# A change to a kernel

A Trainium2 kernel in Tile for eight cores. Each change is traced through the code before it is run; then its result is given, and at the end why.

## The inputs

From the reference program:

~~~python
D_MODEL = 1024
BATCH = 1
SEQ = 256
DEPTH = 2
CHUNK = 64
Q_BLOCK = 128
HEAD_DIM = 64
FOX_HEADS = 6
SB_HEADS = 6
FOX_WIDTH = FOX_HEADS * HEAD_DIM
SB_WIDTH = SB_HEADS * HEAD_DIM
MIX_WIDTH = D_MODEL
SSM_WIDTH = MIX_WIDTH - FOX_WIDTH - SB_WIDTH
SSM_GROUP = 16
SSM_GROUPS = SSM_WIDTH // SSM_GROUP
SSM_STATE = 64
D_FF = 3584
N_EXPERTS = 8
TOP_K = 2
N_DENSE_LAYERS = (DEPTH + 1) // 2
N_MOE_LAYERS = DEPTH // 2
EPS = 1e-6
PROJ_SIZES = (
    FOX_WIDTH, FOX_WIDTH, FOX_WIDTH, FOX_HEADS,
    SB_WIDTH, SB_WIDTH, SB_WIDTH,
    SSM_WIDTH,
)
PROJ_WIDTH = sum(PROJ_SIZES)
PROJ_SPLITS = [int(v) for v in np.cumsum(PROJ_SIZES)[:-1]]
kernel_name = "hybrid_fox_stickbreak_s5_moe_trunk"
~~~

## The kernel

This version passes the check below.

~~~python
import numpy as np
import ml_dtypes
from concourse import mybir
import concourse.bass as bass
BF = mybir.dt.bfloat16
F32 = mybir.dt.float32
HF = mybir.dt.float16
I32 = mybir.dt.int32
ACT = mybir.ActivationFunctionType
ALU = mybir.AluOpType
AX = mybir.AxisListType
G8 = [list(range(8))]
AXES = ("core_a", "core_b", "hbm")
NEG = -1.0e30
EPS = 1e-6
CAP = 128
NA, NB = 10, 3
BUD0 = (5.2, 6.0)
BUD1 = (5.2, 7.0)
BUD_FFN = 15.0
BUD_A2A = 4.4
BUD_H1 = 9.5
BUD_MOE = 3.2
PRE, PRE_C = 3, 88
TIERS = (56, 64, 72, 80, 88, 96, 104, 112, 120, 128)
ARM_ENGINES = [mybir.EngineType.PE, mybir.EngineType.Activation, mybir.EngineType.DVE, mybir.EngineType.SP]
SET6 = "natural_log_exp_and_others"
PI2 = 6.283185307179586
def input_shard_spec():
    return {
        "x": (None, AXES, None),
        "dense_w_gate": (None, None, AXES),
        "dense_w_up": (None, None, AXES),
        "dense_w_down": (None, AXES, None),
        "ssm_a_re": (None, AXES, None),
        "ssm_a_im": (None, AXES, None),
        "ssm_log_dt": (None, AXES),
        "ssm_b_re": (None, AXES, None, None),
        "ssm_b_im": (None, AXES, None, None),
        "ssm_c_re": (None, AXES, None, None),
        "ssm_c_im": (None, AXES, None, None),
        "ssm_d": (None, AXES),
        "moe_w_gate": (None, AXES, None, None),
        "moe_w_up": (None, AXES, None, None),
        "moe_w_down": (None, AXES, None, None),
    }
def _consts():
    p = np.arange(128)[:, None]
    f = np.arange(128)[None, :]
    one = np.ones((128, 128))
    parts = {
        "ident": (p == f) * 1.0,
        "meanD": one / 1024.0,
        "tri": (p <= f) * 1.0,
        "ones": one,
        "ntri": (p >= f) * -8.0,
        "nones": one * -8.0,
        "maskF": np.where(f <= p, 0.0, NEG),
        "maskS": np.where(p < f, 0.0, NEG),
        "blk64": (p // 64 == f // 64) / 64.0,
        "blk16": (p // 16 == f // 16) / 16.0,
        "stri": (p < f) * 1.0,
        "sumT": ((f < 64) & (f // 32 == (f % 32) // 16) & (f % 16 == p % 16)) * 1.0,
        "cmask": ((p // 64 == f // 16) & (f < 32)) * 1.0,
    }
    names = list(parts)
    cb = np.concatenate([parts[n] for n in names], axis=1).astype(ml_dtypes.bfloat16)
    return names, cb
def kernel(tc, ins, outs):
    nc = tc.nc
    GP, SY = nc.gpsimd, nc.sync
    info_ns = mybir.DependencyInfo(mybir.DependencyClass.NoSync, mybir.DependencyReason.DATA)
    info_sync = mybir.DependencyInfo(mybir.DependencyClass.Sync, mybir.DependencyReason.DATA)
    in_order = [False]
    def order(later, earlier):
        tc.add_manual_dep(later.ins, earlier.ins.name, info_ns, reason="order")
        return later
    class InOrder:
        def __init__(self, engine):
            self.engine, self.last = engine, None
        def __getattr__(self, name):
            f = getattr(self.engine, name)
            def call(*args, **kw):
                op = f(*args, **kw)
                if in_order[0]:
                    if self.last is not None:
                        order(op, self.last)
                    self.last = op
                return op
            return call
    V, S, PE = InOrder(nc.vector), InOrder(nc.scalar), InOrder(nc.tensor)
    def keep_order(on):
        in_order[0] = on
        for e in (V, S, PE):
            e.last = None
    pid = SY.partition_id()
    vpid = nc.vector.partition_id()
    S.preload_act_table_set(SET6)
    def tt(out, a, b, op, eng=None):
        return (eng or V).tensor_tensor(out, a, b, op)
    def ts(out, a, s1, s2, op0, op1=None, eng=None):
        if op1 is None:
            return (eng or V).tensor_scalar(out, a, s1, None, op0)
        return (eng or V).tensor_scalar(out, a, s1, s2, op0, op1)
    def stt(out, a, s, b, op0, op1):
        return V.scalar_tensor_tensor(out, a, s, b, op0, op1)
    def mm(out, lhsT, rhs, start, stop):
        return PE.matmul(out, lhsT=lhsT, rhs=rhs, start=start, stop=stop, skip_group_check=True)
    def exchange(dst, src, **pat):
        with tc.collective(replica_groups=G8, shared_outs=[dst], sems=1) as cc:
            (recv,) = cc.sems
            inc = cc.remote_dma_broadcast_einops(dst, src, remote_sem=recv, **pat)
            cc.wait_inc(recv, inc, acquire=[dst])
    names, cb_np = _consts()
    cb_d = nc.inline_tensor(cb_np, name="cb_d")
    eye_d = nc.inline_tensor(np.eye(8, dtype=np.float32), name="eye_d")
    cpool_cm = tc.sbuf_pool(name="cpool", bufs=1)
    cp = cpool_cm.__enter__()
    wpool_cm = tc.sbuf_pool(name="wpool", bufs=1)
    wp = wpool_cm.__enter__()
    mpool_cm = tc.sbuf_pool(name="mpool", bufs=1)
    mp = mpool_cm.__enter__()
    ps_cm = tc.psum_pool(name="ps", bufs=1)
    ps = ps_cm.__enter__()
    def bank(i, shape, dt, name):
        return ps.tile(shape, dt, tag=f"b{i}", name=name)
    x_loc = cp.tile([32, 1024], BF, name="x_loc")
    S.dma_start(out=x_loc[:], in_=ins["x"][0])
    rowA = cp.tile([16, 128], BF, name="rowA")
    rowS = cp.tile([6, 128], BF, name="rowS")
    rowC = cp.tile([6, 128], BF, name="rowC")
    rowB = cp.tile([24, 128], BF, name="rowB")
    cb = cp.tile([128, 128 * len(names)], BF, name="cb")
    S.dma_start(out=cb[:, 0:256], in_=cb_d[:, 0:256])
    S.dma_start(out=rowA[:], in_=ins["attn_norm"].rearrange("l (k p) -> (l k) p", p=128))
    V.memset(rowC[:], 0.0)
    id16 = cp.tile([128, 128], HF, name="id16")
    GP.tensor_copy(id16[:], cb[:, 0:128])
    K = {n: cb[:, i * 128:(i + 1) * 128] for i, n in enumerate(names)}
    triones = cb[:, names.index("tri") * 128:(names.index("tri") + 2) * 128]
    iof = cp.tile([128, 256], F32, name="iof")
    GP.iota(iof[:], [[1, 256]], base=0, channel_multiplier=0, allow_small_or_imprecise_dtypes=True)
    onehot = cp.tile([128, 8], F32, name="onehot")
    one32 = cp.tile([33, 1], F32, name="one32")
    V.memset(one32[:], 1.0)
    epsc = cp.tile([128, 1], F32, name="epsc")
    V.memset(epsc[:], EPS)
    epsb = cp.tile([128, 1], F32, name="epsb")
    V.memset(epsb[0:64], 0.0)
    V.memset(epsb[64:128], EPS)
    NCH = 7
    def chunk_src(kind, c):
        if kind == "d":
            return ins["moe_w_down"][0, 0].rearrange("(b p) d -> p b d", p=128)[:, c * 4:(c + 1) * 4, :]
        w = ins["moe_w_gate" if kind == "g" else "moe_w_up"]
        return w[0, 0].rearrange("(k p) f -> p k f", p=128)[:, :, c * 512:(c + 1) * 512]
    def chunk_tile(pool, kind, c, tag=None):
        shape = [128, 4, 1024] if kind == "d" else [128, 8, 512]
        return pool.tile(shape, BF, name=f"ch_{kind}{c}", tag=tag or f"ch_{kind}{c}")
    chunks = {}
    corder = []
    for c in range(NCH):
        corder += [("g", c), ("u", c)]
    corder += [("d", c) for c in range(NCH)]
    gate_on = {}
    hd6 = pid % 6
    l0_cm = tc.tile_pool(name="l0", bufs=1, side="right")
    l0 = l0_cm.__enter__()
    def load_win(l, pool, dma):
        win = pool.tile([128, 8, 417], BF, name=f"win{l}")
        src = ins["w_in"][l].rearrange("(k p) c -> p k c", p=128)
        def uf():
            dma(win[:, :, 384:416], src[:, :, bass.ds(pid * 32 + 2310, 32)])
            dma(win[:, :, 416:417], src[:, :, bass.ds(hd6 + 1152, 1)])
        def qkv(ms=range(3), dma=dma):
            for m in ms:
                for i in range(2):
                    dma(win[:, :, 128 * m + 64 * i:128 * m + 64 * i + 64], src[:, :, bass.ds(hd6 * 64 + (1158 * i + 384 * m), 64)])
        return win, uf, qkv
    def sdma(out, in_):
        SY.dma_start(out=out, in_=in_)
    win0, ld_uf, ld_qkv = load_win(0, l0, sdma)
    sbw = cp.tile([128, 2, 2, 16], BF, name="sbw")
    scw = cp.tile([32, 2, 2, 2, 64], BF, name="scw")
    dsk = cp.tile([32, 2], BF, name="dsk")
    bfor = cp.tile([128, 12], BF, name="bfor")
    wglu_raw = cp.tile([128, 2, 2, 256], BF, name="wglu_raw")
    wglu = cp.tile([128, 2, 2, 256], BF, name="wglu")
    SY.dma_start(out=rowS[0:2, :], in_=ins["ssm_a_re"].rearrange("l g n -> l (g n)"))
    SY.dma_start(out=rowS[2:4, :], in_=ins["ssm_a_im"].rearrange("l g n -> l (g n)"))
    SY.dma_start(out=rowS[4:6, :].rearrange("l (g n) -> l g n", g=2), in_=ins["ssm_log_dt"][:, :].unsqueeze(2).broadcast_to([2, 2, 64]))
    ld_uf()
    ld_qkv([0])
    sdma(sbw[:, :, 0, :], ins["ssm_b_re"].rearrange("l g n c -> (g n) l c"))
    sdma(sbw[:, :, 1, :], ins["ssm_b_im"].rearrange("l g n c -> (g n) l c"))
    def mid_params():
        for i, nm in enumerate(("ssm_c_re", "ssm_c_im")):
            for r in range(2):
                sdma(scw[:, :, i, r, :], ins[nm].rearrange("l g c n -> (g c) l n"))
        sdma(dsk[:], ins["ssm_d"].rearrange("l c -> c l"))
    def first_params():
        sdma(rowC[0:2, 0:64], ins["fox_q_norm"][:, :])
        sdma(rowC[2:4, 0:64], ins["fox_k_norm"][:, :])
        sdma(onehot[:], eye_d[bass.ds(pid, 1), :].broadcast_to([128, 8]))
        sdma(bfor[:], ins["b_forget"].rearrange("l h -> (l h)").unsqueeze(0).broadcast_to([128, 12]))
        sdma(cb[:, 256:], cb_d[:, 256:])
        sdma(rowC[4:6, :].rearrange("l (i d) -> l i d", i=2), ins["out_norm"][:, 0:768].rearrange("l (i c) -> l i c", i=2)[:, :, bass.ds(hd6 * 64, 64)])
    def late_params():
        sdma(rowB[0:16, :], ins["ffn_norm"].rearrange("l (k p) -> (l k) p", p=128))
        for l in range(2):
            sdma(rowB[16 + 2 * l:18 + 2 * l, :].rearrange("j (r c) -> j r c", r=8), ins["out_norm"][l, 768:1024].rearrange("(r j c) -> j r c", j=2, c=16))
            sdma(rowB[20 + 2 * l:22 + 2 * l, :].rearrange("j (r c) -> j r c", r=8), ins["ssm_b_glu"][l].rearrange("(r j c) -> j r c", j=2, c=16))
        for l in range(2):
            for j in range(2):
                sdma(wglu_raw[:, l, j, :], ins["ssm_w_glu"][l].rearrange("(r j c) d -> j r c d", j=2, c=16)[j])
        sdma(wr[:], ins["moe_w_router"][0].rearrange("(k p) e -> p k e", p=128))
    wr = cp.tile([128, 8, 8], BF, name="wr")
    prfA = cp.tile([128, 16], F32, name="prfA")
    prfS = cp.tile([128, 6], F32, name="prfS")
    prfC = cp.tile([128, 6], F32, name="prfC")
    prfB = cp.tile([128, 28], F32, name="prfB")
    dskf = cp.tile([32, 2], F32, name="dskf")
    def turn(row, n, dst):
        pp0 = bank(7, [128, n], BF, "pp0")
        PE.transpose(pp0[:], row[:], K["ident"][0:n, 0:n])
        V.tensor_copy(dst, pp0[:])
    def params_b():
        turn(rowB, 24, prfB[:, 0:24])
        ts(prfB[:, 24:28], prfB[:, 20:24], -1.0, None, ALU.mult)
    def prep_glu():
        for l in range(2):
            GP.tensor_copy(wglu[:, l].rearrange("p j (m s e) -> p j m s e", m=2, s=8), wglu_raw[:, l].rearrange("p j (s m e) -> p j m s e", m=2, s=8))
    sins = []
    scx = cp.tile([128, 20, 2], F32, name="scx")
    tabs = [cp.tile([128, 2, 256], F32, name=f"tab{l}") for l in range(2)]
    MAGIC = 12582912.0
    TWO_PI = 6.2831852
    def frac_s(eng, dst_s, src, scr):
        ts(scr, src, MAGIC, None, ALU.add, eng=eng)
        ts(scr, scr, -MAGIC, None, ALU.add, eng=eng)
        tt(dst_s, src, scr, ALU.subtract, eng)
    def frac_c(eng, dst_c, dst_s, scr):
        ts(dst_c, dst_s, 0.25, None, ALU.add, eng=eng)
        frac_s(eng, dst_c, dst_c, scr)
    def prep_ssm(tpl):
        are, aim, ldt = prfS[:, 0:2], prfS[:, 2:4], prfS[:, 4:6]
        dt, mag, th, r0, scr, cs, sn, den, u1, u2, cre, cim = (scx[:, i, :] for i in range(12))
        fr = scx[:, 12:14, :]
        order(S.activation(dt, ldt, ACT.Exp), last_norm[0])
        order(tt(th, dt, aim, ALU.mult), last_h[0])
        tt(mag, dt, are, ALU.mult)
        S.activation(mag, mag, ACT.Exp)
        ts(r0, th, 1.0 / PI2, None, ALU.mult)
        frac_s(V, fr[:, 1, :], r0, scr)
        frac_c(V, fr[:, 0, :], fr[:, 1, :], scr)
        sins.append(S.activation(scx[:, 14:16, :], fr, ACT.Sin, scale=TWO_PI))
    def prep_tab(l, tpl):
        t1 = tpl.tile([128, 256], F32, name=f"prt{l}", tag="tz")
        t2 = tpl.tile([128, 256], F32, name=f"prs{l}", tag="yr")
        tf = tpl.tile([128, 2, 256], F32, name=f"ptf{l}", tag="m1")
        ts(t1[:], iof[:], scx[:, 13, l:l + 1], None, ALU.mult)
        frac_s(V, tf[:, 1, :], t1[:], t2[:])
        frac_c(V, tf[:, 0, :], tf[:, 1, :], t2[:])
        return S.activation(tabs[l][:], tf[:], ACT.Sin, scale=TWO_PI)
    def prep_coef():
        are, aim = prfS[:, 0:2], prfS[:, 2:4]
        dt, mag, th, r0, scr, cs, sn, den, u1, u2, cre, cim = (scx[:, i, :] for i in range(12))
        tt(den, are, are, ALU.mult)
        tt(u1, aim, aim, ALU.mult)
        tt(den, den, u1, ALU.add)
        V.reciprocal(den, den)
        tt(cs, scx[:, 14, :], mag, ALU.mult)
        tt(sn, scx[:, 15, :], mag, ALU.mult)
        ts(cs, cs, -1.0, None, ALU.add)
        tt(u1, cs, are, ALU.mult)
        tt(u2, sn, aim, ALU.mult)
        tt(u1, u1, u2, ALU.add)
        tt(cre, u1, den, ALU.mult)
        tt(u1, sn, are, ALU.mult)
        tt(u2, cs, aim, ALU.mult)
        tt(u1, u1, u2, ALU.subtract)
        tt(cim, u1, den, ALU.mult)
    def prep_layer(l, apl, tpl):
        P = {}
        P["fn"] = prfB[:, 8 * l:8 * l + 8]
        P["ons"] = prfB[:, 16 + 2 * l:18 + 2 * l]
        P["nbg"] = prfB[:, 24 + 2 * l:26 + 2 * l]
        P["ona"] = prfC[:, 4 + l:5 + l]
        cre, cim = scx[:, 10, l:l + 1], scx[:, 11, l:l + 1]
        P["tab"] = tabs[l]
        P["mag"] = scx[:, 1, l:l + 1]
        rf = apl.tile([128, 2], F32, name=f"rf{l}")
        bs = tpl.tile([128, 8], F32, name="bs")
        P["gqk"], P["bf"] = rf[0:64, 0:1], rf[:, 1:2]
        sb = sbw[:, l]
        bb = tpl.tile([128, 2, 16], F32, name="bb")
        bt = tpl.tile([128, 2, 16], F32, name="bt")
        bw = tpl.tile([128, 2, 32], BF, name="bw")
        bT = apl.tile([32, 2, 128], BF, name=f"bT{l}")
        cT = apl.tile([128, 3, 32], BF, name=f"cT{l}")
        dD = apl.tile([32, 32], BF, name=f"dD{l}")
        def part_b():
            ts(bb[:, 0, :], sb[:, 0, :], cre, None, ALU.mult)
            ts(bt[:, 0, :], sb[:, 1, :], cim, None, ALU.mult)
            ts(bb[:, 1, :], sb[:, 1, :], cre, None, ALU.mult)
            ts(bt[:, 1, :], sb[:, 0, :], cim, None, ALU.mult)
            V.memset(bw[:], 0.0)
            for j in range(2):
                sl = slice(64 * j, 64 * j + 64)
                ch = slice(16 * j, 16 * j + 16)
                tt(bw[sl, 0, ch], bb[sl, 0, :], bt[sl, 0, :], ALU.subtract)
                tt(bw[sl, 1, ch], bb[sl, 1, :], bt[sl, 1, :], ALU.add)
            pb = bank(7, [32, 2, 128], BF, f"pb{l}")
            for i in range(2):
                PE.transpose(pb[:, i, :], bw[:, i, :], K["ident"])
            V.tensor_copy(bT[:], pb[:])
        def part_f():
            stt(rf[0:64, 0:1], prfC[0:64, l:l + 1], 0.125, prfC[0:64, 2 + l:3 + l], ALU.mult, ALU.mult)
            tt(bs[:, 0:6], bfor[:, 6 * l:6 * l + 6], onehot[:, 0:6], ALU.mult)
            V.tensor_reduce(rf[:, 1:2], bs[:, 0:6], AX.X, ALU.add)
        def part_c():
            pc = bank(7, [128, 2, 32], BF, f"pc{l}")
            for i in range(2):
                PE.transpose(pc[:, i, :], scw[:, l, i].rearrange("c r n -> c (r n)"), K["ident"][0:32, 0:32])
            cm = K["cmask"][:, 0:32]
            tt(cT[:, 0, :], pc[:, 0, :], cm, ALU.mult)
            stt(cT[:, 1, :], pc[:, 0, :], -1.0, cm, ALU.mult, ALU.mult)
            stt(cT[:, 2, :], pc[:, 1, :], -1.0, cm, ALU.mult, ALU.mult)
            V.tensor_copy(dskf[:], dsk[:])
            ts(dD[:], K["ident"][0:32, 0:32], dskf[:, l:l + 1], None, ALU.mult)
        P["bT"], P["cT"], P["dD"] = bT, cT, dD
        P["parts"] = (part_b, part_f, part_c)
        return P
    last_norm = [None]
    last_h = [None]
    def norm_local(xT, gain, h_out, tpl, after=None):
        sq = tpl.tile([128, 8, 32], BF, name="nsq")
        tt(sq[:], xT, xT, ALU.mult)
        pm = bank(6, [128, 32], F32, "pm")
        for k in range(8):
            mm(pm[:], K["meanD"], sq[:, k, :], k == 0, k == 7)
        xg = tpl.tile([128, 8, 32], F32, name="nxg")
        GP.tensor_tensor(xg[:], xT, gain.unsqueeze(2).broadcast_to([128, 8, 32]), ALU.mult)
        rs = tpl.tile([128, 32], F32, name="nrs")
        lnop = S.activation(rs[:], pm[:], ACT.Ln, bias=epsc[:])
        if after is not None:
            order(lnop, after)
        last_norm[0] = S.activation(rs[:], rs[:], ACT.Exp, scale=-0.5)
        rb = rs[:].unsqueeze(1).broadcast_to([128, 8, 32])
        last_h[0] = tt(h_out, xg[:], rb, ALU.mult)
    def warm(after, n, b=4):
        pd = bank(b, [128, 256], F32, "pwarm")
        for i in range(n):
            w = mm(pd[:], K["ident"], cb[:, 0:256], True, True)
            if i == 0 and after is not None:
                tc.add_manual_dep(w.ins, after.ins.name, info_sync, reason="warm")
    def gather_h(h_loc, tpl):
        hall = tpl.tile([128, 8, 8, 32], HF, name="hall")
        warm(last_h[0], 13)
        exchange(hall[:].rearrange("p r k t -> p r (k t)"), h_loc[:].rearrange("p k t -> p (k t)"), repeat="R p f -> S p R f")
        return hall
    def attention(l, win, P, wo, hall, xT, tpl, set6, bud):
        rhs = [hall[:, :, k, :] for k in range(8)]
        pu = bank(2, [128, 264], F32, "pu")
        pqk = bank(0, [128, 2, 256], F32, "pqk")
        pv = bank(1, [128, 256], F32, "pv")
        tab, bT, cT = P["tab"], P["bT"], P["cT"]
        def qkv(i, ks):
            for k in ks:
                dst = pv[:] if i == 2 else pqk[:, i, :]
                mm(dst, win[:, k, 128 * i:128 * i + 128], rhs[k], k == 0, k == 7)
        keep_order(True)
        for k in range(8):
            mm(pu[0:33, 0:256], win[:, k, 384:417], rhs[k], k == 0, k == 7)
        ub = tpl.tile([32, 256], HF, name="ub")
        V.tensor_copy(ub[:], pu[0:32, 0:256])
        frow = tpl.tile([33, 256], F32, name="frow", tag="frow")
        order(S.copy(frow[32:33, :], pu[32:33, 0:256]), set6)
        if l == 0:
            P["parts"][0]()
        qkv(0, range(4))
        pbu = bank(6, [128, 2, 256], F32, "pbu")
        for i in range(2):
            mm(pbu[:, i, :], bT[:, i, :], ub[:], i == 0, i == 1)
        cosb = tab[:, 0:1, :].broadcast_to([128, 2, 256])
        sinb = tab[:, 1:2, :].broadcast_to([128, 2, 256])
        m1 = tpl.tile([128, 2, 256], F32, name="m1", tag="m1")
        m2 = tpl.tile([128, 2, 256], F32, name="m2", tag="m2")
        tt(m1[:], pbu[:], cosb, ALU.mult)
        tt(m2[:], pbu[:], sinb, ALU.mult)
        qkv(0, range(4, 8))
        pfc = pu[:, 256:258]
        for j in range(2):
            mm(pfc[:, j:j + 1], frow[32:33, 128 * j:128 * j + 128], one32[32:33, :], j == 0, j == 1)
        if l == 0:
            turn(rowC, 6, prfC[:])
            P["parts"][1]()
        nx = tpl.tile([128, 2], F32, name="nx")
        ts(nx[:], pfc, P["bf"], -1.0, ALU.add, ALU.mult)
        fe = tpl.tile([128, 2], F32, name="fe")
        ts(fe[:], nx[:], 60.0, None, ALU.min)
        S.activation(fe[:], fe[:], ACT.Exp)
        S.activation(fe[:], fe[:], ACT.Ln, bias=1.0)
        qkv(1, range(8))
        qkv(2, range(5))
        vr = tpl.tile([128, 2, 256], F32, name="vr")
        GP.tensor_tensor(vr[:, 0, :], m1[:, 0, :], m2[:, 1, :], ALU.add)
        GP.tensor_tensor(vr[:, 1, :], m1[:, 1, :], m2[:, 0, :], ALU.subtract)
        magb = P["mag"].broadcast_to([128, 256])
        gr = tpl.tile([128, 2, 256], F32, name="gr", tag="gr")
        q1 = tpl.tile([128, 2, 256], BF, name="q1")
        q2 = tpl.tile([128, 2, 256], BF, name="q2")
        V.tensor_tensor_scan(gr[:, 0, :], magb, vr[:, 0, :], 0.0, ALU.mult, ALU.add)
        GP.tensor_tensor(q1[:, 0, :], gr[:, 0, :], tab[:, 0, :], ALU.mult)
        fs = tpl.tile([128, 2], F32, name="fs")
        tt(fs[:], nx[:], fe[:], ALU.max)
        spt = tpl.tile([128, 2, 384], BF, name="spt")
        fl = tpl.tile([128, 2], F32, name="fl")
        fhb = tpl.tile([128, 2], BF, name="fhb")
        fh = tpl.tile([128, 2], F32, name="fh")
        V.tensor_copy(fhb[:], fs[:])
        V.tensor_copy(fh[:], fhb[:])
        tt(fl[:], fs[:], fhb[:], ALU.subtract)
        V.tensor_tensor_scan(gr[:, 1, :], magb, vr[:, 1, :], 0.0, ALU.mult, ALU.add)
        GP.tensor_tensor(q1[:, 1, :], gr[:, 1, :], tab[:, 0, :], ALU.mult)
        ts(spt[:, 1, 0:256], triones, fl[:, 0:1], None, ALU.mult)
        ts(spt[:, 1, 256:384], triones[:, 0:128], fl[:, 1:2], None, ALU.mult)
        for i in range(2):
            tt(q2[:, i, :], gr[:, i, :], tab[:, 1, :], ALU.mult)
        sq = tpl.tile([64, 2, 256], BF, name="sqqk")
        S.activation(sq[:], pqk[0:64], ACT.Square)
        sbqk = tpl.tile([128, 2, 256], HF, name="sbqk")
        S.copy(sbqk[64:128], pqk[64:128])
        pms = bank(3, [64, 2, 256], F32, "pms")
        mm(pms[:], K["blk64"][0:64, 0:64], sq[:], True, True)
        qkv(2, range(5, 8))
        rqk = tpl.tile([64, 2, 256], F32, name="rqk")
        S.activation(rqk[:], pms[:], ACT.Ln, bias=epsc[0:64, :])
        S.activation(rqk[:], rqk[:], ACT.Exp, scale=-0.5)
        S.activation(spt[:, 0, 0:256], triones, ACT.Copy, scale=fh[:, 0:1])
        S.activation(spt[:, 0, 256:384], triones[:, 0:128], ACT.Copy, scale=fh[:, 1:2])
        pz = bank(4, [128, 384], F32, "pz")
        sq_, sk_ = sbqk[64:128, 0, :], sbqk[64:128, 1, :]
        mm(pz[:, 0:256], sk_[:, 0:128], sq_, True, False)
        mm(pz[:, 256:384], sk_[:, 128:256], sq_[:, 128:256], False, False)
        mm(pz[:, 0:128], K["ident"], K["maskS"], False, False)
        mm(pz[:, 256:384], K["ident"], K["maskS"], False, False)
        qn = tpl.tile([64, 256], HF, name="qn")
        kn = tpl.tile([64, 256], HF, name="kn")
        tz = tpl.tile([128, 384], F32, name="tz", tag="tz")
        stt(qn[:], pqk[0:64, 0, :], P["gqk"], rqk[:, 0, :], ALU.mult, ALU.mult)
        tt(kn[:], pqk[0:64, 1, :], rqk[:, 1, :], ALU.mult)
        if l == 0:
            P["parts"][2]()
        pyy = bank(2, [32, 256], F32, "pyy")
        mm(pyy[:], P["dD"][:], ub[:], True, False)
        mm(pyy[:], cT[:, 0, :], q1[:, 0, :], False, False)
        mm(pyy[:], cT[:, 2, :], q2[:, 0, :], False, False)
        mm(pyy[:], cT[:, 1, :], q2[:, 1, :], False, False)
        mm(pyy[:], cT[:, 2, :], q1[:, 1, :], False, True)
        gb = tpl.tile([32, 256], HF, name="gb")
        gbop = V.tensor_copy(gb[:], pyy[:])
        pf = bank(5, [128, 384], F32, "pf")
        mm(pf[:, 0:128], K["ident"], K["maskF"], True, False)
        mm(pf[:, 256:384], K["ident"], K["maskF"], False, False)
        for h in (1, 0):
            mm(pf[:, 0:128], K["ones"], spt[:, h, 0:128], False, False)
            mm(pf[:, 128:384], K["ones"], spt[:, h, 0:256], False, False)
            mm(pf[:, 256:384], K["ones"], spt[:, h, 256:384], False, False)
        vt = tpl.tile([128, 256], HF, name="vt")
        S.copy(vt[:], pv[:])
        pvt = bank(1, [128, 2, 128], HF, "pvt")
        for j in range(2):
            PE.transpose(pvt[:, j, :], vt[:, 128 * j:128 * j + 128], id16[:])
        vb = tpl.tile([128, 2, 128], HF, name="vb")
        mm(pf[:, 0:128], qn[:, 0:128], kn[:, 0:128], False, False)
        mm(pf[:, 128:384], qn[:, 128:256], kn[:, 0:256], False, True)
        S.copy(vb[:], pvt[:])
        ts(tz[:], pz[:], 480.0, None, ALU.min)
        S.activation(tz[:], tz[:], ACT.Exp, scale=0.125)
        S.activation(tz[:], tz[:], ACT.Ln, bias=1.0)
        pump(bud[0], gbop)
        yall = tpl.tile([128, 2, 32], HF, name="yall")
        exchange(yall[:], gb[:], rearrange="R (j c) (S t) -> S (R c) j t", sizes={"j": 2, "c": 16, "S": 8})
        nm = tpl.tile([128, 2], F32, name="nm")
        V.tensor_reduce(nm[:, 0:1], pf[:, 0:128], AX.X, ALU.max, negate=True)
        V.tensor_reduce(nm[:, 1:2], pf[:, 128:384], AX.X, ALU.max, negate=True)
        sp = tpl.tile([128, 384], HF, name="sp")
        stt(sp[:], pz[:], 0.125, tz[:], ALU.mult, ALU.max)
        pr = tpl.tile([128, 384], HF, name="pr")
        S.activation(pr[:, 0:128], pf[:, 0:128], ACT.Exp, bias=nm[:, 0:1])
        S.activation(pr[:, 128:384], pf[:, 128:384], ACT.Exp, bias=nm[:, 1:2])
        ppt = bank(0, [128, 384], HF, "ppt")
        mm(pz[:, 0:256], K["ntri"], sp[:, 0:256], False, False)
        mm(pz[:, 128:256], K["nones"], sp[:, 256:384], False, False)
        mm(pz[:, 256:384], K["ntri"], sp[:, 256:384], False, True)
        for i in range(3):
            PE.transpose(ppt[:, 128 * i:128 * i + 128], pr[:, 128 * i:128 * i + 128], id16[:])
        az = tpl.tile([128, 384], HF, name="az")
        S.activation(az[:], pz[:], ACT.Exp, scale=0.125)
        ptb = tpl.tile([128, 384], HF, name="ptb")
        V.tensor_copy(ptb[:], ppt[:])
        gw = tpl.tile([128, 2, 32], F32, name="gw")
        gall = tpl.tile([128, 2, 32], HF, name="gall")
        tt(gw[:], yall[:], yall[:], ALU.mult)
        ts(gw[:], gw[:], 0.044715, 1.0, ALU.mult, ALU.add)
        tt(gw[:], gw[:], yall[:], ALU.mult)
        py = bank(3, [128, 256], F32, "py")
        mm(py[64:128, :], vb[:, 0, 64:128], az[:, 0:256], True, False)
        mm(py[64:128, 128:256], vb[:, 1, 64:128], az[:, 256:384], False, True)
        mm(py[0:64, :], vb[:, 0, 0:64], ptb[:, 0:256], True, False)
        mm(py[0:64, 128:256], vb[:, 1, 0:64], ptb[:, 256:384], False, True)
        pss = bank(6, [1, 256], F32, "pss")
        mm(pss[:], K["ones"][:, 0:1], ptb[:, 0:256], True, False)
        mm(pss[:, 128:256], K["ones"][:, 0:1], ptb[:, 256:384], False, True)
        S.activation(gw[:], gw[:], ACT.Exp, scale=-1.5957691216057308)
        ts(gw[:], gw[:], 1.0, None, ALU.add)
        V.reciprocal(gw[:], gw[:])
        tt(gall[:], gw[:], yall[:], ALU.mult)
        ysq = tpl.tile([128, 256], BF, name="ysq")
        S.activation(ysq[:], py[:], ACT.Square)
        se = tpl.tile([1, 256], BF, name="se")
        S.activation(se[:], pss[:], ACT.Square, scale=EPS ** 0.5)
        pym = bank(5, [128, 256], F32, "pym")
        mm(pym[:], K["blk64"], ysq[:], True, False)
        mm(pym[0:64], K["ones"][0:1, 0:64], se[:], False, True)
        if l == 0:
            params_b()
            prep_glu()
        pgl = bank(1, [128, 2, 32], F32, "pgl")
        for m in range(2):
            for k in range(2):
                mm(pgl[:, m, :], wglu[:, l, k, 128 * m:128 * m + 128], gall[:, k, :], m == 0 and k == 0, k == 1)
        yr = tpl.tile([128, 256], F32, name="yr", tag="yr")
        S.activation(yr[:], pym[:], ACT.Ln, bias=epsb[:])
        S.activation(yr[:], yr[:], ACT.Exp, scale=-0.5)
        mixT = tpl.tile([128, 256], HF, name="mixT")
        pump(bud[1], stt(mixT[:], py[:], P["ona"], yr[:], ALU.mult, ALU.mult))
        mixall = tpl.tile([128, 8, 32], HF, name="mixall")
        exchange(mixall[:], mixT[:], rearrange="R p (S t) -> S p R t")
        th = tpl.tile([128, 2, 32], F32, name="glth")
        for m in range(2):
            S.activation(th[:, m, :], pgl[:, m, :], ACT.Exp, bias=P["nbg"][:, m:m + 1], scale=-1.0)
        ts(th[:], th[:], 1.0, None, ALU.add)
        V.reciprocal(th[:], th[:])
        gs = tpl.tile([128, 2, 32], F32, name="gs")
        tt(gs[:], th[:], gall[:], ALU.mult)
        gsq = tpl.tile([128, 2, 32], BF, name="gsq")
        S.activation(gsq[:], gs[:], ACT.Square)
        pgm = bank(1, [128, 2, 32], F32, "pgm")
        mm(pgm[:], K["blk16"], gsq[:], True, True)
        grs = tpl.tile([128, 2, 32], F32, name="grs")
        S.activation(grs[:], pgm[:], ACT.Ln, bias=epsc[:])
        S.activation(grs[:], grs[:], ACT.Exp, scale=-0.5)
        mixs = tpl.tile([128, 2, 32], HF, name="mixs")
        for m in range(2):
            stt(mixs[:, m, :], gs[:, m, :], P["ons"][:, m:m + 1], grs[:, m, :], ALU.mult, ALU.mult)
        force(wo)
        pw = bank(7, [128, 8, 32], F32, "pw")
        for k in range(8):
            r = mixall[:, k, :] if k < 6 else mixs[:, k - 6, :]
            for m in range(8):
                mm(pw[:, m, :], wo[:, k, 128 * m:128 * m + 128], r, m == 0 and k == 0, k == 7)
        x1 = mp.tile([128, 8, 32], F32, name="xT", bufs=2)
        tt(x1[:], pw[:], xT, ALU.add)
        keep_order(False)
        return x1
    def reduce_add(pT, xT, tpl):
        pall = mp.tile([128, 8, 256], HF, name="pall", tag="pall")
        exchange(pall[:], pT[:].rearrange("p s k t -> p s (k t)"), rearrange="R p S f -> S p R f")
        pr_ = bank(7, [128, 256], F32, "pred")
        for r in range(8):
            mm(pr_[:], K["ident"], pall[:, r, :], r == 0, r == 7)
        x1 = mp.tile([128, 8, 32], F32, name="xT", bufs=2)
        tt(x1[:], pr_[:].rearrange("p (k t) -> p k t", k=8), xT, ALU.add)
        return x1
    pT_last = [None]
    def partial_out(l, mk, pT):
        for hf in range(4):
            pd = bank(3 + hf % 3, [128, 2, 256], F32, "pd")
            for i in range(2):
                mk(2 * hf + i, pd[:, i, :], i == 0)
            dst = pT[:, :, 2 * hf:2 * hf + 2, :]
            src = pd[:].rearrange("p k (s t) -> p s k t", s=8)
            if hf % 2 == 0:
                pT_last[0] = V.tensor_copy(dst, src)
            else:
                S.copy(dst, src)
    act_cm = tc.tile_pool(name="act", bufs=1)
    ap_ = act_cm.__enter__()
    px = bank(6, [128, 8, 32], BF, "px")
    for k in range(8):
        PE.transpose(px[:, k, :], x_loc[:, 128 * k:128 * k + 128], K["ident"][0:32, 0:32])
    x0 = mp.tile([128, 8, 32], F32, name="xT", bufs=2)
    V.tensor_copy(x0[:], px[:])
    turn(rowA, 16, prfA[:])
    turn(rowS, 6, prfS[:])
    h_loc = mp.tile([128, 8, 32], HF, name="hloc", bufs=2)
    norm_local(x0[:], prfA[:, 0:8], h_loc[:], ap_)
    late_win = []
    ld_qkv([1, 2], lambda out, in_: late_win.append(SY.dma_start(out=out, in_=in_)))
    tc.add_manual_dep(late_win[0].ins, last_h[0].ins.name, info_sync, reason="behind the exchange")
    for a, b in zip(late_win[1:], late_win):
        order(a, b)
    first_params()
    hall = gather_h(h_loc, ap_)
    prep_ssm(ap_)
    sins.append(prep_tab(0, ap_))
    prep_coef()
    P0 = prep_layer(0, cp, ap_)
    P1 = prep_layer(1, cp, ap_)
    for i, sn_ in enumerate(sins):
        order(sn_, last_norm[0] if i == 0 else sins[i - 1])
    set6 = order(S.preload_act_table_set(SET6), sins[-1])
    dg_ = l0.tile([128, 8, 448], BF, name="dwg")
    du_ = l0.tile([128, 8, 448], BF, name="dwu")
    dd_ = l0.tile([128, 4, 1024], BF, name="dwd")
    hist = []
    pend = []
    DEPTH = 5
    def push(out, in_, us):
        pend.append((out, in_, us))
    def pump(us=1e9, after=None, paced=True):
        t = 0.0
        while pend and t + pend[0][2] / 2 < us:
            out, in_, c = pend.pop(0)
            t += c
            d = SY.dma_start(out=out, in_=in_)
            if after is not None:
                tc.add_manual_dep(d.ins, after.ins.name, info_sync, reason="pace")
                after = None
            if hist:
                order(d, hist[-1])
            if paced and len(hist) >= DEPTH:
                tc.add_manual_dep(d.ins, hist[-DEPTH].ins.name, info_sync, reason="pace")
            hist.append(d)
    def force(t):
        while any(o.tensor.name == t[:].tensor.name for o, _, _ in pend):
            pump(pend[0][2])
    def load_wo(l, pool):
        wo = pool.tile([128, 8, 1024], BF, name=f"wo{l}")
        src = ins["w_out"][l]
        for h in range(2):
            ks = slice(3 * h, 3 * h + 3)
            push(wo[0:64, ks, :], src[0:384, :].rearrange("(k p) d -> p k d", p=64)[:, ks, :], 1.19)
            push(wo[64:128, ks, :], src[384:768, :].rearrange("(k p) d -> p k d", p=64)[:, ks, :], 1.19)
        for j in range(2):
            push(wo[:, 6 + j, :], src[768:1024, :].rearrange("(r j c) d -> j r c d", j=2, c=16)[j], 0.8)
        return wo
    def fill_chunk(key, flat):
        n = 4 if key[0] == "d" else 8
        t = flat.rearrange("p (b d) -> p b d", b=n)
        chunks[key] = t
        src = chunk_src(*key)
        n = n // 4
        for h in range(4):
            push(t[:, n * h:n * h + n, :], src[:, n * h:n * h + n, :], 0.79)
    def load_chunk(pool, key):
        fill_chunk(key, chunk_tile(pool, *key)[:].rearrange("p b d -> p (b d)"))
    wo0 = load_wo(0, l0)
    for t, nm in ((dg_, "dense_w_gate"), (du_, "dense_w_up")):
        src = ins[nm][0].rearrange("(k p) f -> p k f", p=128)
        for h in range(4):
            push(t[:, 2 * h:2 * h + 2, :], src[:, 2 * h:2 * h + 2, :], 0.7)
    for b in range(3):
        push(dd_[:, b, :], ins["dense_w_down"][0, 128 * b:128 * b + 128], 0.8)
    push(dd_[0:64, 3, :], ins["dense_w_down"][0, 384:448], 0.4)
    win1, ld_uf, ld_qkv = load_win(1, ap_, lambda out, in_: push(out, in_, 0.7))
    ld_uf()
    ld_qkv()
    for key in corder[:NA]:
        load_chunk(wp, key)
    pump(1.2)
    mid_params()
    pump(3.6)
    late_params()
    pump(5.0)
    x1 = attention(0, win0, P0, wo0, hall, x0[:], ap_, set6, BUD0)
    h_loc = mp.tile([128, 8, 32], HF, name="hloc", bufs=2)
    norm_local(x1[:], P0["fn"], h_loc[:], ap_)
    hall = gather_h(h_loc, ap_)
    pump(BUD_FFN, last_norm[0])
    for t in (dg_, du_, dd_):
        force(t)
    hid = ap_.tile([128, 4, 256], HF, name="hid")
    sin1 = prep_tab(1, ap_)
    order(sin1, last_norm[0])
    for part in P1["parts"]:
        part()
    for b in range(4):
        n = 128 if b < 3 else 64
        pg = bank(b % 3, [128, 2, 256], F32, "pg")
        for i, w in enumerate((dg_, du_)):
            for k in range(8):
                mm(pg[0:n, i, :], w[:, k, 128 * b:128 * b + n], hall[:, :, k, :], k == 0, k == 7)
        th = ap_.tile([128, 256], F32, name="fth", bufs=2)
        ftanh = order(S.activation(th[0:n], pg[0:n, 0, :], ACT.Tanh, scale=0.5), sin1)
        stt(th[0:n], th[0:n], 1.0, pg[0:n, 0, :], ALU.add, ALU.mult)
        stt(hid[0:n, b, :], th[0:n], 0.5, pg[0:n, 1, :], ALU.mult, ALU.mult)
    set6 = order(S.preload_act_table_set(SET6), ftanh)
    pT = mp.tile([128, 8, 8, 32], HF, name="pT")
    def mk_dense(m, out, first):
        for b in range(4):
            n = 128 if b < 3 else 64
            mm(out, dd_[0:n, b, 128 * m:128 * m + 128], hid[0:n, b, :], first and b == 0, b == 3)
    partial_out(0, mk_dense, pT)
    pump(BUD_A2A, pT_last[0])
    x2 = reduce_add(pT, x1[:], ap_)
    l0_cm.__exit__(None, None, None)
    bpool_cm = tc.tile_pool(name="bpool", bufs=1, side="right", reuse_waits="tile")
    bp = bpool_cm.__enter__()
    queued = pend[:]
    pend.clear()
    wo1 = load_wo(1, bp)
    pend.extend(queued)
    for key in corder[NA:NA + NB]:
        load_chunk(bp, key)
    h_loc = mp.tile([128, 8, 32], HF, name="hloc", bufs=2)
    norm_local(x2[:], prfA[:, 8:16], h_loc[:], ap_, after=set6)
    hall = gather_h(h_loc, ap_)
    pump(BUD_H1, last_norm[0])
    force(win1)
    x3 = attention(1, win1, P1, wo1, hall, x2[:], ap_, set6, BUD1)
    h_loc = mp.tile([128, 8, 32], HF, name="hloc", bufs=2)
    norm_local(x3[:], P1["fn"], h_loc[:], ap_)
    act_cm.__exit__(None, None, None)
    late_cm = tc.tile_pool(name="late", bufs=1, reuse_waits="tile")
    lp = late_cm.__enter__()
    hrow = lp.tile([32, 1040], HF, name="hrow")
    hr = lp.tile([128, 2, 1040], HF, name="hr")
    sel = lp.tile([128, 2, CAP], BF, name="sel")
    hg = lp.tile([128, 8, CAP], HF, name="hg")
    selT = lp.tile([CAP, 2, 128], HF, name="selT")
    gc = lp.tile([CAP, 1], F32, name="gc")
    hd = lp.tile([128, 28, CAP], BF, name="hd")
    yTb = lp.tile([128, 8, CAP], BF, name="yTb")
    yb = lp.tile([CAP, 1024], BF, name="yb")
    GP.memset(yTb[:], 0.0)
    rest = corder[NA + NB:]
    NLP = 3
    for key in rest[:NLP]:
        load_chunk(lp, key)
    wo1v = wo1[:].rearrange("p k d -> p (k d)").rearrange("p (h f) -> p h f", h=2)
    for i, key in enumerate(rest[NLP:NLP + 2]):
        fill_chunk(key, wo1v[:, i, :])
    reused = rest[NLP + 2:]
    plg = bank(1, [32, 8], F32, "plg")
    for k in range(8):
        mm(plg[:], h_loc[:, k, :], wr[:, k, :], k == 0, k == 7)
    top = mp.tile([32, 8], F32, name="top")
    V.max(top[:], plg[:])
    gt = mp.tile([32, 4], F32, name="gt")
    ge = mp.tile([32, 3, 8], F32, name="ge")
    gexp = S.activation(gt[:, 0:1], top[:, 0:1], ACT.Exp, bias=top[:, 1:2], scale=-1.0)
    ts(ge[:, 0, :], plg[:], top[:, 0:1], None, ALU.is_ge)
    stt(ge[:, 1, :], plg[:], top[:, 1:2], ge[:, 0, :], ALU.is_ge, ALU.subtract)
    ts(gt[:, 1:2], gt[:, 0:1], 1.0, None, ALU.add)
    V.reciprocal(gt[:, 2:3], gt[:, 1:2])
    stt(ge[:, 2, :], ge[:, 1, :], gt[:, 0:1], ge[:, 0, :], ALU.mult, ALU.add)
    phs = [bank(b, [32, 512], HF, "ph") for b in (0, 3)]
    for k in range(8):
        PE.transpose(phs[k // 4][:, 128 * (k % 4):128 * (k % 4) + 128], h_loc[:, k, :], id16[:])
    hcop = S.copy(hrow[:, 0:512], phs[0][:])
    V.tensor_copy(hrow[:, 512:1024], phs[1][:])
    ts(hrow[:, 1024:1032], ge[:, 2, :], gt[:, 2:3], None, ALU.mult)
    hlast = stt(hrow[:, 1032:1040], ge[:, 2, :], gt[:, 2:3], hrow[:, 1024:1032], ALU.mult, ALU.subtract)
    x3p = mp.tile([128, 2, 8, 32], BF, name="x3p")
    GP.tensor_copy(x3p[:, 0], x3[:])
    GP.tensor_tensor(x3p[:, 1], x3[:], x3p[:, 0], ALU.subtract)
    pump(BUD_MOE, hlast)
    pump(4.8, paced=False)
    pred = [bank((2, 7)[n], [32, 512], F32, "pred") for n in range(2)]
    for k in range(8):
        for i in range(2):
            op = mm(pred[k // 4][:, 128 * (k % 4):128 * (k % 4) + 128], x3p[:, i, k, :], K["ident"], k % 4 == 0 and i == 0, False)
            if k == 0 and i == 0:
                tc.add_manual_dep(op.ins, hlast.ins.name, info_sync, reason="behind the rows")
    warm(hlast, 5)
    order(order(nc.scalar.preload_act_table_set("exp_and_others"), gexp), hcop)
    exchange(hr[:], hrow[:], repeat="R (j p) f -> S (R p) j f", sizes={"p": 16})
    gate = mp.tile([128, 2], F32, name="gate")
    ghi = hr[:, :, bass.ds(vpid + 1024, 1)].rearrange("p j o -> p (j o)")
    glo = hr[:, :, bass.ds(vpid + 1032, 1)].rearrange("p j o -> p (j o)")
    mkb = mp.tile([128, 2], BF, name="mkb")
    ts(mkb[:], ghi, 0.0, None, ALU.is_gt)
    NT = len(TIERS)
    tier = mp.tile([1, 16], F32, name="tier")
    for i, c in enumerate(TIERS):
        GP.memset(tier[:, i:i + 1], c + 0.5)
    pcn = bank(6, [1, 1], F32, "pcn")
    for j in range(2):
        mm(pcn[:], K["ones"][:, 0:1], mkb[:, j:j + 1], j == 0, j == 1)
    ge_ = mp.tile([1, 16], F32, name="tge")
    cnt = mp.tile([1, 1], I32, name="cnt")
    ts(ge_[:, 0:NT], tier[:, 0:NT], pcn[:], None, ALU.is_lt)
    with nc.allow_low_precision("a count of at most 16"):
        V.tensor_reduce(cnt[:], ge_[:, 0:NT], AX.X, ALU.add)
    mk_ = mp.tile([128, 2], F32, name="mk_")
    ts(mk_[:], ghi, 0.0, None, ALU.is_gt)
    pp = bank(5, [128, 4], F32, "pp")
    mm(pp[:, 0:1], K["stri"], mkb[:, 0:1], True, True)
    mm(pp[:, 1:2], K["stri"], mkb[:, 1:2], False, False)
    mm(pp[:, 1:2], K["ones"], mkb[:, 0:1], False, True)
    pos = mp.tile([128, 4], F32, name="pos")
    V.tensor_copy(pos[:, 0:2], pp[:, 0:2])
    ghl = mp.tile([128, 2, 2], BF, name="ghl")
    tt(gate[:], ghi, glo, ALU.add)
    V.tensor_copy(ghl[:, :, 0], gate[:])
    tt(ghl[:, :, 1], gate[:], ghl[:, :, 0], ALU.subtract)
    pT = mp.tile([128, 2, 2, 512], BF, name="pTr", tag="pT")
    def select(base):
        for j in range(2):
            ts(sel[:, j, :], iof[:, base:base + CAP], pos[:, j:j + 1], mk_[:, j:j + 1], ALU.is_equal, ALU.mult)
        for q in range(2):
            pgt = bank(3 + q, [128, 4, CAP], F32, "pgt")
            for kk in range(4):
                k = 4 * q + kk
                for j in range(2):
                    mm(pgt[:, kk, :], hr[:, j, 128 * k:128 * k + 128], sel[:, j, :], kk == 0 and j == 0, j == 1)
            (V.tensor_copy if q == 0 else S.copy)(hg[:, 4 * q:4 * q + 4, :], pgt[:])
        pst = bank(1, [CAP, 2, 128], BF, "pst")
        for j in range(2):
            PE.transpose(pst[:, j, :], sel[:, j, :], K["ident"])
        pgc = bank(6, [CAP, 2], F32, "pgc")
        for j in range(2):
            mm(pgc[:], sel[:, j, :], ghl[:, j, :], j == 0, j == 1)
        V.tensor_reduce(gc[:], pgc[:], AX.X, ALU.add)
        ts(selT[:], pst[:], gc[:], None, ALU.mult)
    def block(b2, c0, c1, getw):
        pb2 = bank((0, 1, 3, 4)[b2 % 4], [128, 2, 2, c1 - c0], F32, "pb2")
        for bb in range(2):
            b = 2 * b2 + bb
            c, r = b // 4, b % 4
            for i, kd in enumerate("gu"):
                w = getw(kd, c)
                for k in range(8):
                    mm(pb2[:, i, bb, :], w[:, k, 128 * r:128 * r + 128], hg[:, k, c0:c1], k == 0 and i == 0 and bb == 0, k == 7)
        th = mths[b2 % 2][:, :, 0:c1 - c0]
        S.activation(th, pb2[:, 0], ACT.Tanh, scale=0.5)
        stt(th, th, 1.0, pb2[:, 0], ALU.add, ALU.mult)
        stt(hd[:, 2 * b2:2 * b2 + 2, c0:c1], th, 0.5, pb2[:, 1], ALU.mult, ALU.mult)
    def expert(C, getw, done=0):
        for b2 in range(14):
            if b2 >= done:
                block(b2, 0, C, getw)
            elif C > PRE_C:
                block(b2, PRE_C, C, getw)
        pys = [bank(5 + n, [128, 4, C], F32, "pyd") for n in range(2)]
        steps = [(b, range(8)) for b in range(20)] + [(b, range(4 * n, 4 * n + 4)) for n in range(2) for b in range(20, 28)]
        for b, ms in steps:
            w = getw("d", b // 4)
            for m in ms:
                mm(pys[m // 4][:, m % 4, :], w[:, b % 4, 128 * m:128 * m + 128], hd[:, b, 0:C], b == 0 and m % 4 == 0, b == 27)
        V.tensor_copy(yTb[:, 0:4, 0:C], pys[0][:])
        S.copy(yTb[:, 4:8, 0:C], pys[1][:])
    def combine(accumulate):
        for n in range(2):
            pyt = bank(n, [CAP, 512], BF, "pyt")
            for m in range(4):
                PE.transpose(pyt[:, 128 * m:128 * m + 128], yTb[:, 4 * n + m, :], K["ident"])
            if n == 0:
                V.tensor_copy(yb[:, 0:512], pyt[:])
            else:
                S.copy(yb[:, 512:1024], pyt[:])
        for i in range(4):
            n, j = i // 2, i % 2
            pd = bank(3 + i, [128, 512], F32, "pd")
            mm(pd[:], selT[:, j, :], yb[:, 512 * n:512 * n + 512], True, True)
            dst = pT[:, n, j, :]
            if accumulate:
                tt(dst, pd[:], dst, ALU.add)
            elif j == 0:
                V.tensor_copy(dst, pd[:])
            else:
                S.copy(dst, pd[:])
    mths = [mp.tile([128, 2, CAP], F32, name=f"mth{i}") for i in range(2)]
    tier_reg = nc.values_load(cnt[0:1, 0:1], engines=ARM_ENGINES, min_val=0, max_val=NT)
    by_engine = {e: tier_reg for e in ARM_ENGINES}
    tc.switch_hint(by_engine, NT + 1, label="tier")
    select(0)
    for b2 in range(PRE):
        block(b2, 0, PRE_C, lambda kd, c: chunks[(kd, c)])
    hist0, pend0 = list(hist), list(pend)
    chunks0 = dict(chunks)
    firsts = [chunks0[k] for k in corder[:len(reused)]]
    for arm in tc.Switch(by_engine, NT + 1, hint="tier"):
        hist[:] = hist0
        pend[:] = pend0
        pump()
        chunks.clear()
        chunks.update(chunks0)
        def getw(kd, c):
            key = (kd, c)
            if key not in chunks:
                i = reused.index(key)
                fill_chunk(key, firsts[i].rearrange("p b d -> p (b d)"))
                pump()
            return chunks[key]
        expert(TIERS[min(arm, NT - 1)], getw, PRE)
        combine(False)
        if arm == NT:
            cache = {}
            def getw2(kd, c):
                if cache.get(kd, (None,))[0] != c:
                    i = "gud".index(kd)
                    t = chunks0[corder[i]].rearrange("p b d -> p (b d)").rearrange("p (b d) -> p b d", b=4 if kd == "d" else 8)
                    SY.dma_start(out=t, in_=chunk_src(kd, c))
                    cache[kd] = (c, t)
                return cache[kd][1]
            select(CAP)
            expert(CAP, getw2)
            combine(True)
        warm(None, 14, b=0)
    hist[:] = hist0
    pallr = mp.tile([128, 2, 2, 512], BF, name="pallr", tag="pall")
    orow = mp.tile([32, 2, 512], BF, name="orow")
    oall = chunks0[corder[-NCH - 1]].rearrange("p b d -> p (b d)")[:, 0:2048].rearrange("p (n j f) -> p n j f", n=2, j=2)
    od = outs[0][0].rearrange("(r j p) f -> j r p f", j=2, p=16)
    def exchange2(dst, src, **pat):
        with tc.collective(replica_groups=G8, shared_outs=[dst[:, n] for n in range(2)], sems=2) as cc:
            incs = [cc.remote_dma_broadcast_einops(dst[:, n], src[:, n], remote_sem=cc.sems[n], **pat) for n in range(2)]
            for n in range(2):
                cc.wait_inc(cc.sems[n], incs[n], acquire=[dst[:, n]])
                yield n
    for n in exchange2(pallr[:], pT[:], rearrange="R (S p) j f -> S (R p) j f", sizes={"p": 16, "S": 8}):
        for j in range(2):
            mm(pred[n][:], K["sumT"][:, 32 * j:32 * j + 32], pallr[:, n, j, :], False, j == 1)
        (S.copy if n else V.tensor_copy)(orow[:, n, :], pred[n][:])
    for n in exchange2(oall, orow[:], repeat="R (j p) f -> S (R p) j f", sizes={"p": 16}):
        for j in range(2):
            (SY if j else S).dma_start(out=od[j][:, :, 512 * n:512 * n + 512], in_=oall[:, n, j, :])
    late_cm.__exit__(None, None, None)
    bpool_cm.__exit__(None, None, None)
    ps_cm.__exit__(None, None, None)
    mpool_cm.__exit__(None, None, None)
    wpool_cm.__exit__(None, None, None)
    cpool_cm.__exit__(None, None, None)
~~~

## The check

Each version is built for the chip and then run in the instruction-level simulator with its race detector on. The run must end, and the outputs must be finite and agree with the reference within bounds. A version can fail by a data race, a semaphore race, a deadlock, NaN or inf, wrong values, a read of memory that it has not written, or a refusal by the build. The simulator fills memory that was never written with NaN and refuses most reads of bytes that still belong to an earlier tile. Tile gives a tile its slot at its first write; tiles of one tag take their slots in the order in which the code first writes them, while other ready work may be reordered; a deadlock over slots is found when the kernel is built.

## Change 1, to the kernel above

~~~diff
--- before.py
+++ after.py
@@ -21,7 +21,6 @@
 BUD_A2A = 4.4
 BUD_H1 = 9.5
 BUD_MOE = 3.2
-PRE, PRE_C = 3, 88
 TIERS = (56, 64, 72, 80, 88, 96, 104, 112, 120, 128)
 ARM_ENGINES = [mybir.EngineType.PE, mybir.EngineType.Activation, mybir.EngineType.DVE, mybir.EngineType.SP]
 SET6 = "natural_log_exp_and_others"
@@ -797,10 +796,11 @@
         V.tensor_reduce(cnt[:], ge_[:, 0:NT], AX.X, ALU.add)
     mk_ = mp.tile([128, 2], F32, name="mk_")
     ts(mk_[:], ghi, 0.0, None, ALU.is_gt)
-    pp = bank(5, [128, 4], F32, "pp")
+    pp = bank(1, [128, 4], F32, "pp")
     mm(pp[:, 0:1], K["stri"], mkb[:, 0:1], True, True)
     mm(pp[:, 1:2], K["stri"], mkb[:, 1:2], False, False)
-    mm(pp[:, 1:2], K["ones"], mkb[:, 0:1], False, True)
+    ppop = mm(pp[:, 1:2], K["ones"], mkb[:, 0:1], False, True)
+    warm(ppop, 4)
     pos = mp.tile([128, 4], F32, name="pos")
     V.tensor_copy(pos[:, 0:2], pp[:, 0:2])
     ghl = mp.tile([128, 2, 2], BF, name="ghl")
@@ -818,7 +818,7 @@
                 for j in range(2):
                     mm(pgt[:, kk, :], hr[:, j, 128 * k:128 * k + 128], sel[:, j, :], kk == 0 and j == 0, j == 1)
             (V.tensor_copy if q == 0 else S.copy)(hg[:, 4 * q:4 * q + 4, :], pgt[:])
-        pst = bank(1, [CAP, 2, 128], BF, "pst")
+        pst = bank(5, [CAP, 2, 128], BF, "pst")
         for j in range(2):
             PE.transpose(pst[:, j, :], sel[:, j, :], K["ident"])
         pgc = bank(6, [CAP, 2], F32, "pgc")
@@ -826,25 +826,31 @@
             mm(pgc[:], sel[:, j, :], ghl[:, j, :], j == 0, j == 1)
         V.tensor_reduce(gc[:], pgc[:], AX.X, ALU.add)
         ts(selT[:], pst[:], gc[:], None, ALU.mult)
-    def block(b2, c0, c1, getw):
-        pb2 = bank((0, 1, 3, 4)[b2 % 4], [128, 2, 2, c1 - c0], F32, "pb2")
+    def block(b2, C, getw):
+        pb2 = bank(3 + b2 % 3, [128, 2, 2, C], F32, "pb2")
         for bb in range(2):
             b = 2 * b2 + bb
             c, r = b // 4, b % 4
             for i, kd in enumerate("gu"):
                 w = getw(kd, c)
                 for k in range(8):
-                    mm(pb2[:, i, bb, :], w[:, k, 128 * r:128 * r + 128], hg[:, k, c0:c1], k == 0 and i == 0 and bb == 0, k == 7)
-        th = mths[b2 % 2][:, :, 0:c1 - c0]
+                    mm(pb2[:, i, bb, :], w[:, k, 128 * r:128 * r + 128], hg[:, k, 0:C], k == 0 and i == 0 and bb == 0, k == 7)
+        th = mths[b2 % 2][:, :, 0:C]
         S.activation(th, pb2[:, 0], ACT.Tanh, scale=0.5)
         stt(th, th, 1.0, pb2[:, 0], ALU.add, ALU.mult)
-        stt(hd[:, 2 * b2:2 * b2 + 2, c0:c1], th, 0.5, pb2[:, 1], ALU.mult, ALU.mult)
-    def expert(C, getw, done=0):
-        for b2 in range(14):
-            if b2 >= done:
-                block(b2, 0, C, getw)
-            elif C > PRE_C:
-                block(b2, PRE_C, C, getw)
+        stt(hd[:, 2 * b2:2 * b2 + 2, 0:C], th, 0.5, pb2[:, 1], ALU.mult, ALU.mult)
+    def expert(C, getw, pre=None):
+        if pre:
+            S.activation(thx[:], pre[0][:], ACT.Tanh, scale=0.5)
+            stt(thx[:], thx[:], 1.0, pre[0][:], ALU.add, ALU.mult)
+            stt(hx, thx[:], 0.5, pre[1][:], ALU.mult, ALU.mult)
+        for b2 in range(2 if pre else 0, 14):
+            block(b2, C, getw)
+            if pre and b2 == 5:
+                phx = bank(6, [128, 4, CAP], BF, "phx")
+                for b in range(4):
+                    PE.transpose(phx[:, b, :], hx[:, 128 * b:128 * b + 128], K["ident"])
+                S.copy(hd[:, 0:4, 0:C], phx[:, :, 0:C])
         pys = [bank(5 + n, [128, 4, C], F32, "pyd") for n in range(2)]
         steps = [(b, range(8)) for b in range(20)] + [(b, range(4 * n, 4 * n + 4)) for n in range(2) for b in range(20, 28)]
         for b, ms in steps:
@@ -855,7 +861,7 @@
         S.copy(yTb[:, 4:8, 0:C], pys[1][:])
     def combine(accumulate):
         for n in range(2):
-            pyt = bank(n, [CAP, 512], BF, "pyt")
+            pyt = bank(3 + n, [CAP, 512], BF, "pyt")
             for m in range(4):
                 PE.transpose(pyt[:, 128 * m:128 * m + 128], yTb[:, 4 * n + m, :], K["ident"])
             if n == 0:
@@ -864,7 +870,7 @@
                 S.copy(yb[:, 512:1024], pyt[:])
         for i in range(4):
             n, j = i // 2, i % 2
-            pd = bank(3 + i, [128, 512], F32, "pd")
+            pd = bank((5, 6, 3, 4)[i], [128, 512], F32, "pd")
             mm(pd[:], selT[:, j, :], yb[:, 512 * n:512 * n + 512], True, True)
             dst = pT[:, n, j, :]
             if accumulate:
@@ -878,8 +884,14 @@
     by_engine = {e: tier_reg for e in ARM_ENGINES}
     tc.switch_hint(by_engine, NT + 1, label="tier")
     select(0)
-    for b2 in range(PRE):
-        block(b2, 0, PRE_C, lambda kd, c: chunks[(kd, c)])
+    pre = []
+    for i, kd in enumerate("gu"):
+        p0 = bank(i, [CAP, 512], F32, "p0")
+        for k in range(8):
+            mm(p0[:], hg[:, k, :], chunks[(kd, 0)][:, k, :], k == 0, k == 7)
+        pre.append(p0)
+    hx = yb[:, 0:512]
+    thx = mp.tile([CAP, 512], F32, name="thx", tag="pall")
     hist0, pend0 = list(hist), list(pend)
     chunks0 = dict(chunks)
     firsts = [chunks0[k] for k in corder[:len(reused)]]
@@ -896,7 +908,7 @@
                 fill_chunk(key, firsts[i].rearrange("p b d -> p (b d)"))
                 pump()
             return chunks[key]
-        expert(TIERS[min(arm, NT - 1)], getw, PRE)
+        expert(TIERS[min(arm, NT - 1)], getw, pre)
         combine(False)
         if arm == NT:
             cache = {}
@@ -910,7 +922,8 @@
             select(CAP)
             expert(CAP, getw2)
             combine(True)
-        warm(None, 14, b=0)
+        for _ in range(14):
+            mm(pre[0][:, 0:256], K["ident"], cb[:, 0:256], True, True)
     hist[:] = hist0
     pallr = mp.tile([128, 2, 2, 512], BF, name="pallr", tag="pall")
     orow = mp.tile([32, 2, 512], BF, name="orow")
~~~

### Trace

1. Diff, hunk by hunk.
 - `PRE, PRE_C` removed.
 - `pp` moves from bank 5 to bank 1. The last `pp` matmul is named `ppop`, and `warm(ppop, 4)` adds four matmuls into bank 4.
 - `pst` moves from bank 1 to bank 5.
 - `block` loses its column range and writes `pb2` to banks 3, 4, 5 in rotation.
 - `expert` takes `pre`, computes `hx` in `yb[:, 0:512]` through `thx`, skips blocks 0 and 1, and fills `hd[:, 0:4]` through `phx` in bank 6.
 - `pyt` moves to banks 3, 4. `pd` moves to banks 5, 6, 3, 4.
 - Two `p0` tiles in banks 0 and 1 are written before the Switch. `thx` takes tag `pall`.
 - The arm's closing warm-up writes `pre[0]` instead of a fresh tile in bank 0.

2. Removed names. `PRE` and `PRE_C` were used in `expert`, in the loop of three blocks and in the call `expert(..., PRE)`. All three are replaced, so no stale name remains. The second call, `expert(CAP, getw2)`, has `pre=None` and runs `range(0, 14)`.

3. `pp` in bank 1. The earlier tile there is `plg`, read by `V.max`, `ts(ge[:, 0, :], plg[:]...)` and the following `stt`. None of these depends on `pp`, so the slot comes free. The `pp` group still begins with `start=True`; the write to column 1 with `start=False` meets a cleared bit and overwrites, and the third matmul adds. This agrees with the zero-region rule of the Trainium skill's PSUM page, which clears a whole bank per quadrant written. `pos` reads columns 0 and 1, both written.

4. `warm(ppop, 4)`. `mm` returns the matmul, so `.ins` exists. Could tag b4 make a cycle? The order is `pwarm` after `hlast`, `pwarm` after `ppop`, then `pgt` with q=1. The second `pwarm` needs `ppop`, which needs `mkb`; `pgt` needs `sel`, which needs `pos`, which needs `pp`. Every edge points forward. The dependency joins two PE instructions, the earlier first, so a wait on it can be met.

5. `select` banks. `pgt` uses 3 and 4, `pst` 5, `pgc` 6. Bank 3 held `phs[1]`, read by `V.tensor_copy(hrow[:, 512:1024], ...)`. Bank 6 held `pcn`, read by the `is_lt` operation. Bank 5 last held attention's `pym`, read by the `Ln`. `pst` is released by `ts(selT[:], pst[:], ...)`, and `pgc` by the reduction. These are all earlier than the arm tiles in banks 5 and 6.

6. The `p0` matmuls. For each of g and u, eight matmuls use `hg[:, k, :]` ([128, 128]) as stationary and `chunks[(kd, 0)][:, k, :]` ([128, 512] bf16) as moving operand. The output is 128 by 512 fp32, 2048 bytes, exactly one bank. Is `hg` whole? `select(0)` fills k 0 to 3 and 4 to 7 with all `CAP` columns, so the wider read past column 88 is written data. The old blocks 0 and 1 read chunks g0 and u0 at the same point after the same pumps, and the pump calls are not edited. The mixed fp16 and bf16 operands are also those of the old block. Bank 0 held `phs[0]`, freed by `hcop`; bank 1 held `pp`, freed by the copy to `pos`.

7. The hidden values by hand. `p0[t, f]` is the sum over d of hg[d, t] * w[d, f]. `thx` becomes tanh(g/2), then (tanh+1)*g, then `hx` is half that times up, matching `block`. Each `stt` has only one PSUM tensor input, which the VectorE limit requires. Transpose b=0 takes features 0 to 127, b=3 takes 384 to 511. The skipped blocks are b2=0 (b=0,1) and b2=1 (b=2,3), with c=0 and r=0..3, the same features. The bf16 transposes write an even unit-step run of 128 with bf16 output; `phx` takes 4*128*2 = 1024 bytes.

8. Could `hd` be read unwritten? For C=56, blocks 2 to 13 write b 4 to 27 over 0:56, and `S.copy(hd[:, 0:4, 0:C], phx[:, :, 0:C])` writes the rest. The down steps read `hd[:, b, 0:C]` only. For C=128, the extents agree as well. Columns of `yTb` beyond C keep the memset zero.

9. Arm banks by trip. b2=2 uses 5, b2=3 uses 3, b2=4 uses 4, b2=5 uses 5, b2=11 uses 5, b2=12 uses 3, b2=13 uses 4. `pys` then takes 5 after block 11's reads and 6 after the `phx` copy. `pyt` takes 3 and 4 after blocks 12 and 13. `pd` takes 5 and 6 after the `yTb` copies, then 3 and 4 after the `yb` copies. No tile needs a later one of its tag. In the overflow arm, the second `select` and `expert` repeat this in banks 3 to 6. `pred` keeps 2 and 7, `pre` keeps 0 and 1, and nothing in an arm asks for those tags.

10. `yb` reuse. `hx` is read by the four transposes; `combine` later writes `yb[:, 0:512]` from `pyt`, which depends on the down products and so on `hd`. The same tile carries the write-after-read dependency, and the second expert does not use `hx`.

11. `thx` on tag `pall`. It needs 512*4 = 2048 bytes; `pall` needs 8*256*2 = 4096, so the slot does not grow. Layer 0's `pall` was finished by `reduce_add`. Could a peer write `pallr` while `thx` is live? `pallr` is a later tile of the tag, first written by the exchange after the Switch, and its source `pT` is produced in the arms. The slot must pass from `thx`, and the collective names `dst` in `shared_outs`. The lowering of the ready signal is not printed; `oall` likewise lies over chunk u6, read inside the arms, and is exposed through the same call.

12. A tile first written inside one arm and used in all of them: does `thx` add a new kind of lifetime? `yb` had that lifetime already. What differs is that `thx` has a successor in its slot, placed after all arms in code.

13. Closing warm-up. Fourteen matmuls overwrite `pre[0][:, 0:256]` after the `Tanh` and first `stt` read it, ordered by the tile. Could arm 1 read arm 0's overwritten bytes? Only one arm runs; each starts from the `p0` result. An earlier analogue is arm 0 loading d6 over g1, which arm 1's block 3 reads.

14. Chunk reuse. `reused` is d4, d5, d6 over g0, u0, g1. g0 and u0 are last read by `p0`, and g1 by blocks 2 and 3, in the same tiles, so the refills wait.

15. Weighing: no fault follows from the printed lines. The riskiest new access is `thx` sharing the slot that peers fill as `pallr`; `shared_outs=[dst[:, n] for n in range(2)]` with the tag's first-write order closes it. The forecast is that the check is passed, with residual doubt over slot handling across Switch arms.

Verdict before the run: it passes the check (chance of passing: 82 in 100).

### Result

The version passed the check.

## Why change 1 passed

A near version deadlocked:

~~~text
concourse.bass_interp.DeadlockException: Deadlock detected!
Tile pb2_1573 (needed by I-1574, InstMatmult from kernel.py::83) is waiting for a slot of tag 'b0' of pool 'ps' (bufs=1); all of that tag's slots are held by p0_1462.
Tile pb2_1609 (needed by I-1610, InstMatmult from kernel.py::83) is waiting for a slot of tag 'b1' of pool 'ps' (bufs=1); all of that tag's slots are held by p0_1471.
Tile pb2_1795 (needed by I-1796, InstMatmult from kernel.py::83) is waiting for a slot of tag 'b3' of pool 'ps' (bufs=1); all of that tag's slots are held by pb2_1651.
[cut]
~~~

From that version to this one (the hunks that bear on the fault; 3 others are left out):

~~~diff
--- before.py
+++ after.py
@@ -828,5 +828,5 @@
         ts(selT[:], pst[:], gc[:], None, ALU.mult)
     def block(b2, C, getw):
-        pb2 = bank((3, 4, 0, 1)[(b2 + 2) % 4], [128, 2, 2, C], F32, "pb2")
+        pb2 = bank(3 + b2 % 3, [128, 2, 2, C], F32, "pb2")
         for bb in range(2):
             b = 2 * b2 + bb
@@ -862,5 +862,5 @@
     def combine(accumulate):
         for n in range(2):
-            pyt = bank(n, [CAP, 512], BF, "pyt")
+            pyt = bank(3 + n, [CAP, 512], BF, "pyt")
             for m in range(4):
                 PE.transpose(pyt[:, 128 * m:128 * m + 128], yTb[:, 4 * n + m, :], K["ident"])
@@ -923,5 +923,6 @@
             expert(CAP, getw2)
             combine(True)
-        warm(None, 14, b=0)
+        for _ in range(14):
+            mm(pre[0][:, 0:256], K["ident"], cb[:, 0:256], True, True)
     hist[:] = hist0
     pallr = mp.tile([128, 2, 2, 512], BF, name="pallr", tag="pall")
~~~

The change leaves `pre[0]` and `pre[1]` in banks 0 and 1 before the Switch and reads them inside every arm. With `bufs=1`, each tile keeps its tag's only slot, and Tile releases a tile only after all its accessors. The riskiest place is therefore any other tile of tags `b0` or `b1` first written in the arms.

`pb2 = bank(3 + b2 % 3, ...)` and `pyt = bank(3 + n, ...)` keep the arm tiles in banks 3 to 6. The closing warm-up writes `pre[0][:, 0:256]` itself instead of asking for a new `b0` tile.

The near version rotated `pb2` over banks 3, 4, 0, 1, put `pyt` in 0 and 1, and ended with `warm(None, 14, b=0)`. The build found that `pb2_1573` waits for `b0`, held by `p0_1462`, and `pb2_1609` for `b1`, held by `p0_1471`. The message does not say which accessor kept them held. Likely it is the reads in other arms: each arm is traced with its own `S.activation(thx[:], pre[0][:], ...)`, so a slot wanted in one arm waits for readers that lie in later arms. No program came out, so nothing reached a chip.

The moves of `pp` and `pst` were not run separately.

The trace in hindsight. The forecast was right. Step 9 decided it, with "`pre` keeps 0 and 1, and nothing in an arm asks for those tags"; its bank rotation recounts correctly (block 11 in 5, 12 in 3, 13 in 4). Step 15 ranked `thx` and the `pall` slot as riskiest, whereas the near version broke on tags `b0` and `b1`. Step 12 saw the cross-arm lifetime but raised it only for `thx`, though the `p0` tiles, written before the Switch and read in every arm, also live across the arms. The pass settles the doubt about a deadlock over slots across arms for this version, since that is found when the kernel is built. Step 11 rested partly on the lowering of the ready signal, which is not printed.

To carry over. When a tile written before a Switch is read in its arms, list every tile of the same tag first written inside any arm, warm-ups included; with `bufs=1` none may need that slot.
